# Down-projection schedule: more seven-product steps per column block, with precomputed weight sums spilled to DRAM

A Trainium2 kernel in Tile, reviewed for correctness before it was run.

## The reference

~~~python
import jax, jax.numpy as jnp
from jax import lax
import numpy as np
D_MODEL = 2048
BATCH = 1
SEQ = 256
DEPTH = 1
HEAD_DIM = 128
N_FOX = 6
N_SB = 6
N_MEM = 4
N_MEM_TOK = 256
D_FF = 5632
CONV_W = 3
BLOCK_Q = 128
N_BRANCH = 3
EPS = 1e-6
FOX_W = N_FOX * HEAD_DIM
SB_W = N_SB * HEAD_DIM
MEM_W = N_MEM * HEAD_DIM
IN_COLS = 3 * FOX_W + N_FOX + 3 * SB_W + MEM_W + N_BRANCH * D_MODEL
kernel_name = 'fox_stickbreak_memory_gated_hybrid'
def rms_norm(t, g):
    tf = t.astype(jnp.float32)
    y = tf * lax.rsqrt(jnp.mean(tf * tf, axis=-1, keepdims=True) + EPS)
    return (y * g.astype(jnp.float32)).astype(t.dtype)
def split_heads(t, n):
    b, s, _ = t.shape
    return t.reshape(b, s, n, HEAD_DIM).transpose(0, 2, 1, 3)
def merge_heads(t):
    b, h, s, d = t.shape
    return t.transpose(0, 2, 1, 3).reshape(b, s, h * d)
def to_blocks(t):
    b, h, s = t.shape[:3]
    nb = s // BLOCK_Q
    t = t.reshape((b, h, nb, BLOCK_Q) + t.shape[3:])
    return jnp.moveaxis(t, 2, 0)
def from_blocks(t):
    nb, b, h, q, d = t.shape
    return jnp.moveaxis(t, 0, 2).reshape(b, h, nb * q, d)
def forgetting_attention(q, k, v, log_f):
    s_len = q.shape[2]
    scale = HEAD_DIM ** -0.5
    c = jnp.cumsum(log_f, axis=-1)
    key_pos = jnp.arange(s_len)
    def block(args):
        q_blk, c_blk, i = args
        q_pos = i * BLOCK_Q + jnp.arange(BLOCK_Q)
        s = jnp.einsum('bhqd,bhkd->bhqk', q_blk, k).astype(jnp.float32) * scale
        s = s + c_blk[..., :, None] - c[..., None, :]
        s = jnp.where(key_pos[None, :] <= q_pos[:, None], s, -jnp.inf)
        p = jax.nn.softmax(s, axis=-1)
        return jnp.einsum('bhqk,bhkd->bhqd', p.astype(v.dtype), v)
    nb = s_len // BLOCK_Q
    out = lax.map(block, (to_blocks(q), to_blocks(c), jnp.arange(nb)))
    return from_blocks(out)
def stick_breaking_attention(q, k, v):
    s_len = q.shape[2]
    scale = HEAD_DIM ** -0.5
    key_pos = jnp.arange(s_len)
    def block(args):
        q_blk, i = args
        q_pos = i * BLOCK_Q + jnp.arange(BLOCK_Q)
        z = jnp.einsum('bhqd,bhkd->bhqk', q_blk, k).astype(jnp.float32) * scale
        before = key_pos[None, :] < q_pos[:, None]
        log_beta = jax.nn.log_sigmoid(z)
        log_1m = jnp.where(before, log_beta - z, 0.0)
        log_remain = lax.cumsum(log_1m, axis=log_1m.ndim - 1, reverse=True) - log_1m
        a = jnp.where(before, jnp.exp(log_beta + log_remain), 0.0)
        return jnp.einsum('bhqk,bhkd->bhqd', a.astype(v.dtype), v)
    nb = s_len // BLOCK_Q
    out = lax.map(block, (to_blocks(q), jnp.arange(nb)))
    return from_blocks(out)
def memory_attention(q, k, v):
    s = jnp.einsum('bhqd,bhmd->bhqm', q, k).astype(jnp.float32) * (HEAD_DIM ** -0.5)
    p = jax.nn.softmax(s, axis=-1)
    return jnp.einsum('bhqm,bhmd->bhqd', p.astype(v.dtype), v)
def causal_depthwise_conv(u, w, b):
    c = u.shape[-1]
    y = lax.conv_general_dilated(u, w[:, None, :], window_strides=(1,),
                                 padding=[(CONV_W - 1, 0)],
                                 dimension_numbers=('NWC', 'WIO', 'NWC'),
                                 feature_group_count=c)
    return y + b
def setup_inputs(seed: int = 0) -> dict:
    key = jax.random.key(seed)
    ks = jax.random.split(key, 24)
    f32 = jnp.float32
    nrm = lambda k, shape, fan_in: jax.random.normal(k, shape, f32) * (fan_in ** -0.5)
    gain = lambda k, shape: 1.0 + 0.05 * jax.random.normal(k, shape, f32)
    x = jax.random.normal(ks[0], (BATCH, SEQ, D_MODEL), f32)
    mem = jax.random.normal(ks[1], (BATCH, N_MEM_TOK, D_MODEL), f32)
    b_forget = (jnp.linspace(1.0, 6.0, N_FOX, dtype=f32)[None, :]
                + 0.1 * jax.random.normal(ks[4], (DEPTH, N_FOX), f32))
    return {
        'x': x,
        'mem': mem,
        'g_mix': gain(ks[2], (DEPTH, D_MODEL)),
        'w_in': nrm(ks[3], (DEPTH, D_MODEL, IN_COLS), D_MODEL),
        'b_forget': b_forget,
        'g_q_fox': gain(ks[5], (DEPTH, HEAD_DIM)),
        'g_k_fox': gain(ks[6], (DEPTH, HEAD_DIM)),
        'g_mem': gain(ks[7], (DEPTH, D_MODEL)),
        'w_mem_kv': nrm(ks[8], (DEPTH, D_MODEL, 2 * MEM_W), D_MODEL),
        'g_q_mem': gain(ks[9], (DEPTH, HEAD_DIM)),
        'g_k_mem': gain(ks[10], (DEPTH, HEAD_DIM)),
        'w_br_fox': nrm(ks[11], (DEPTH, FOX_W, D_MODEL), FOX_W),
        'w_br_sb': nrm(ks[12], (DEPTH, SB_W, D_MODEL), SB_W),
        'w_br_mem': nrm(ks[13], (DEPTH, MEM_W, D_MODEL), MEM_W),
        'b_gate': 0.01 * jax.random.normal(ks[14], (DEPTH, N_BRANCH, D_MODEL), f32),
        'w_out': nrm(ks[15], (DEPTH, D_MODEL, D_MODEL), D_MODEL),
        'g_ffn': gain(ks[16], (DEPTH, D_MODEL)),
        'w_up': nrm(ks[17], (DEPTH, D_MODEL, 2 * D_FF), D_MODEL),
        'conv_w': nrm(ks[18], (DEPTH, CONV_W, 2 * D_FF), CONV_W),
        'conv_b': 0.01 * jax.random.normal(ks[19], (DEPTH, 2 * D_FF), f32),
        'w_down': nrm(ks[20], (DEPTH, D_FF, D_MODEL), D_FF),
    }
def reference(x, mem, g_mix, w_in, b_forget, g_q_fox, g_k_fox, g_mem, w_mem_kv,
              g_q_mem, g_k_mem, w_br_fox, w_br_sb, w_br_mem, b_gate, w_out,
              g_ffn, w_up, conv_w, conv_b, w_down):
    b, s, _ = x.shape
    cuts = np.cumsum([FOX_W, FOX_W, FOX_W, N_FOX, SB_W, SB_W, SB_W, MEM_W]).tolist()
    for l in range(DEPTH):
        h = rms_norm(x, g_mix[l])
        proj = h @ w_in[l]
        fq, fk, fv, f_logit, sq, sk, sv, mq, gates = jnp.split(proj, cuts, axis=-1)
        qa = rms_norm(split_heads(fq, N_FOX), g_q_fox[l])
        ka = rms_norm(split_heads(fk, N_FOX), g_k_fox[l])
        va = split_heads(fv, N_FOX)
        log_f = jax.nn.log_sigmoid(f_logit.astype(jnp.float32) + b_forget[l].astype(jnp.float32))
        o_fox = merge_heads(forgetting_attention(qa, ka, va, log_f.transpose(0, 2, 1)))
        o_sb = merge_heads(stick_breaking_attention(split_heads(sq, N_SB), split_heads(sk, N_SB),
                                                    split_heads(sv, N_SB)))
        mkv = rms_norm(mem, g_mem[l]) @ w_mem_kv[l]
        mk, mv = jnp.split(mkv, 2, axis=-1)
        qm = rms_norm(split_heads(mq, N_MEM), g_q_mem[l])
        km = rms_norm(split_heads(mk, N_MEM), g_k_mem[l])
        o_mem = merge_heads(memory_attention(qm, km, split_heads(mv, N_MEM)))
        g = jax.nn.sigmoid(gates.reshape(b, s, N_BRANCH, D_MODEL) + b_gate[l])
        merged = (g[:, :, 0] * (o_fox @ w_br_fox[l])
                  + g[:, :, 1] * (o_sb @ w_br_sb[l])
                  + g[:, :, 2] * (o_mem @ w_br_mem[l]))
        x = x + merged @ w_out[l]
        h2 = rms_norm(x, g_ffn[l])
        u = causal_depthwise_conv(h2 @ w_up[l], conv_w[l], conv_b[l])
        u_gate, u_val = jnp.split(u, 2, axis=-1)
        x = x + (jax.nn.silu(u_gate) * u_val) @ w_down[l]
    return x
_drawn_inputs = setup_inputs
def setup_inputs(seed=0):
    import zlib
    import numpy as np
    out = dict(_drawn_inputs(seed))
    spreads = {}
    factors = {'g_q_fox': 6.513,
     'g_k_fox': 7.273,
     'g_mem': 8.0,
     'g_q_mem': 8.0,
     'g_k_mem': 8.0,
     'b_gate': 8.0,
     'conv_b': 29.339,
     'g_ffn': 5.923}
    for name, (base, spread) in spreads.items():
        noise = np.random.default_rng([zlib.crc32(name.encode()), seed]).standard_normal(out[name].shape)
        drawn = base * np.exp(spread * noise) if base else spread * noise
        out[name] = __import__('jax').numpy.asarray(drawn.astype(out[name].dtype))
    for name, factor in factors.items():
        out[name] = (out[name] * factor).astype(out[name].dtype)
    return out
~~~

## The kernel before

This version passed the check below.

Parts that the change does not touch are left out, as marked.

~~~python
from collections import deque
from contextlib import ExitStack
import concourse.bass as bass
import concourse.tile as tile
from concourse import mybir
from concourse.masks import make_identity
from concourse._compat import with_exitstack
F32 = mybir.dt.float32
F32R = mybir.dt.float32r
AF = mybir.ActivationFunctionType
ALU = mybir.AluOpType
AX = mybir.AxisListType
P = 128
S = 256
NT = S // P
D = 2048
KT = D // P
HD = 128
N_FOX, N_SB, N_MEM = 6, 6, 4
FOX_W, SB_W, MEM_W = N_FOX * HD, N_SB * HD, N_MEM * HD
D_FF = 5632
FT = D_FF // P
EPS = 1e-6
SCALE = HD ** -0.5
NEG = -3.0e38
C_LOGIT = 3 * FOX_W
C_SB = C_LOGIT + N_FOX
C_MQ = C_SB + 3 * SB_W
C_GATE = C_MQ + MEM_W
PIECE = 1024
WBUFS = 4
SBUFS = 4
BLOCKS = 14
WINDOW = 2
PLANS = ("eeeee" + "se" * 5 + "sse" + "s" + "eee", "e" + "se" * 3 + "sse" * 4 + "see")
AHEAD = 2
GATE_PLANS = (("e" * 8, "esesesee", "esesesee"), ("eeesesee", "esesesee", "esesesee"))
GATE_SEVENS = 3
OUT_PLANS = ("eeesesee", "eeesesee")
OUT_SEVENS = 2
NSEVEN = tuple(plan.count("s") for plan in PLANS)
@with_exitstack
def hybrid_block(
    ctx: ExitStack,
    tc: tile.TileContext,
    x: bass.AP,
    mem: bass.AP,
    g_mix: bass.AP,
    w_in: bass.AP,
    b_forget: bass.AP,
    g_q_fox: bass.AP,
    g_k_fox: bass.AP,
    g_mem: bass.AP,
# ... lines 54 to 67 left out
):
    nc = tc.nc
    nc.scalar.preload_act_table_set("natural_log_exp_and_others")
    cst = ctx.enter_context(tc.tile_pool(name="cst", bufs=1))
    wp = ctx.enter_context(tc.tile_pool(name="wp", bufs=WBUFS))
    xt_pool = ctx.enter_context(tc.tile_pool(name="xt_pool", bufs=1))
    sm = ctx.enter_context(tc.tile_pool(name="sm", bufs=4))
    idle = cst.tile([P, 384], mybir.dt.bfloat16, name="idle")
    nc.vector.memset(idle, 0.0)
    sm_pad = sm.tile([P, 160], F32, tag="pad", bufs=1, name="sm_pad")
    nc.gpsimd.memset(sm_pad, 0.0)
    ppx = ctx.enter_context(ExitStack())
    pp = ppx.enter_context(tc.tile_pool(name="pp", bufs=8, space=bass.MemoryType.PSUM))
    xrs = ctx.enter_context(ExitStack())
    xrp = xrs.enter_context(tc.tile_pool(name="xrp", bufs=1, side="right", reuse_waits="tile"))
    dram = ctx.enter_context(tc.tile_pool(name="dram", bufs=1, space=bass.MemoryType.DRAM))
    pp2 = []
    def bank(name):
        if pp2:
            return two_banks(name)[:, 0]
        return pp.tile([P, 512], F32, tag="bank", name=name)
# ... lines 89 to 95 left out
    def later(gen):
        waiting.append(gen)
    def tick():
        while waiting and len(active) < window[0]:
            active.append([waiting.popleft(), 0])
        for a in list(active):
            if a[1] > 0:
# ... lines 103 to 119 left out
    def piece(src, a, n, name):
        raw = wp.tile([P, PIECE], F32, tag="raw", name=f"raw_{name}")
        hi = wp.tile([P, PIECE], F32R, tag="hi", bufs=SBUFS, name=f"hi_{name}")
        lo = wp.tile([P, PIECE], F32R, tag="lo", bufs=SBUFS, name=f"lo_{name}")
        m = a * n
        load = nc.sync.dma_start(raw[:, :m].rearrange("p (a n) -> p a n", a=a), src)
        if pinned[0] or in_order[0]:
            tc.keep_in_program_order(load)
        pin(nc.scalar.copy(hi[:, :m], raw[:, :m]))
        pin(nc.vector.tensor_tensor(lo[:, :m], raw[:, :m], hi[:, :m].bitcast(F32), ALU.subtract))
# ... lines 130 to 133 left out
    def passes(o, xk, t, wh, wl, first, last):
# ... lines 135 to 138 left out
        nc.tensor.matmul(o, lhsT=xh, rhs=wl, start=False, stop=last)
    def product(x_of, w, nk, n0, n, name):
        ps = [bank(f"{name}_{t}") for t in range(NT)]
        wv = w.rearrange("(k p) n -> p k n", p=P)
        for k in range(0, nk, 2):
            a = min(2, nk - k)
            wh, wl = piece(wv[:, k : k + a, n0 : n0 + n], a, n, f"{name}_{k}")
            order = [(j, t) for j in range(a) for t in range(NT)]
            if k + a == nk:
# ... lines 148 to 155 left out
    def transposed(dst, src, g, k, name, between=None):
# ... lines 157 to 172 left out
        if between:
            low(0)
            between()
            high(1)
        else:
            high(1)
            low(0)
        low(1)
    ident = cst.tile([P, P], F32, name="ident")
    make_identity(nc, ident)
    xres = xrp.tile([P, NT, D], F32, name="xres")
    xv = x[0].rearrange("(t p) d -> p t d", p=P)
    mv = mem[0].rearrange("(t p) d -> p t d", p=P)
    memres = xt_pool.tile([P, NT, D], F32, tag="xt", name="memres")
    def load_rows(q, srcs, name):
        n = sum(r for _, r in srcs)
        rows = cst.tile([n, P], F32, name=f"rows_{name}")
# ... lines 190 to 194 left out
    def to_columns(rows, dst, name):
        n = rows.shape[0]
        ps = bank(f"cols_{name}")
        nc.tensor.transpose(ps[:, :n], rows, ident[:n, :n])
        pin(nc.vector.tensor_copy(dst, ps[:, :n]))
    tiles_of = lambda g: g.rearrange("(k p) -> k p", p=P)
    def mem_piece(k):
        pin(nc.sync.dma_start(memres[:, :, k * P : (k + 2) * P], mv[:, :, k * P : (k + 2) * P]))
    rows_mem = load_rows(nc.scalar, [(tiles_of(g_mem[0]), KT)], "mem")
    mem_piece(0)
    bfor = cst.tile([P, N_FOX], F32, name="bfor")
    ones = cst.tile([P, P], F32, name="ones")
    nc.gpsimd.memset(ones, 1.0)
    upto = cst.tile([P, P], F32, name="upto")
    nc.gpsimd.affine_select(
        upto, ones, pattern=[[1, P]], compare_op=ALU.is_ge, fill=0.0, base=0, channel_multiplier=-1
    )
    after = cst.tile([P, P], F32, name="after")
    nc.gpsimd.affine_select(
        after, ones, pattern=[[-1, P]], compare_op=ALU.is_gt, fill=0.0, base=0, channel_multiplier=1
    )
    qscale = cst.tile([P, 1], F32, name="qscale")
    nc.vector.memset(qscale, SCALE)
    keep_busy(7)
    gmem_c = cst.tile([P, KT], F32, name="gmem_c")
    to_columns(rows_mem, gmem_c, "mem")
    gmix_c = cst.tile([P, 2 * KT + 4], F32, name="gmix_c")
# ... lines 222 to 224 left out
    gh = cst.tile([P, 4], F32, name="gh")
    taps = cst.tile([P, 4, 2 * FT], F32, name="taps")
    def constants():
        rows_mix = load_rows(
            nc.gpsimd,
            [(tiles_of(g_mix[0]), KT), (tiles_of(g_ffn[0]), KT)]
            + [(g, 1) for g in (g_q_fox, g_k_fox, g_q_mem, g_k_mem)],
            "mix",
        )
        nc.gpsimd.dma_start(bfor, b_forget[0].partition_broadcast(P))
        taps_rows = block("taps_rows")[: 2 * FT, : 4 * P].rearrange("c (j p) -> c j p", p=P)
        nc.gpsimd.dma_start(taps_rows[:, :3], conv_w[0].rearrange("j (c p) -> c j p", p=P))
        nc.gpsimd.dma_start(taps_rows[:, 3], tiles_of(conv_b[0]))
        yield 3
        to_columns(rows_mix, gmix_c, "mix")
# ... lines 240 to 245 left out
    def rsqrt_mean(dst, ss, n, count, name):
        a = sm.tile([P, 16], F32, tag="nwa", name=f"nwa_{name}")
        t = sm.tile([P, 16], F32, tag="nwt", name=f"nwt_{name}")
        y = sm.tile([P, 16], F32, tag="nwy", name=f"nwy_{name}")
# ... lines 250 to 256 left out
    def square_part(ss, src, n, name):
        for t in range(NT):
            junk = sm.tile([P, 512], F32, tag="junk", bufs=2, name=f"junk_{name}_{t}_{n}")
# ... lines 260 to 264 left out
    def row_rstd(dst, ss, name):
        tot = sm.tile([P, NT], F32, tag="tot", name=f"tot_{name}")
        nc.vector.tensor_reduce(tot, ss, AX.X, ALU.add)
        rsqrt_mean(dst, tot, NT, D, name)
    rstd = cst.tile([P, NT], F32, name="rstd")
    rstd_m = cst.tile([P, NT], F32, name="rstd_m")
    rstd_f = cst.tile([P, NT], F32, name="rstd_f")
    ssm = cst.tile([P, NT, 4], F32, name="ssm")
    ssx = cst.tile([P, NT, 4], F32, name="ssx")
    ssf = cst.tile([P, NT, 4], F32, name="ssf")
    mix = ctx.enter_context(ExitStack())
    op = mix.enter_context(tc.tile_pool(name="op", bufs=1))
    bp = mix.enter_context(tc.tile_pool(name="bp", bufs=BLOCKS))
    gp = mix.enter_context(tc.tile_pool(name="gp", bufs=4))
    def block(name, dt=F32):
        return bp.tile([P, 1024], dt, tag="blk", name=name)
# ... lines 281 to 289 left out
    def norm_heads(ps, rs, name):
        y = plain_heads(ps, rs, name)
        ss = sm.tile([P, NT * 4], F32, tag="hss", name=f"hss_{name}")
        for t in range(NT):
            sq = sm.tile([P, 512], F32, tag="junk", bufs=2, name=f"sq_{name}_{t}")
# ... lines 295 to 298 left out
        r = sm.tile([P, NT * 4], F32, tag="hr", name=f"hr_{name}")
# ... lines 300 to 306 left out
    def heads_T(y, dst, gs, delay, name):
        yield delay
        for pr in range(2):
# ... lines 310 to 317 left out
            if gs[pr] is None:
                nc.vector.tensor_copy(out_v, ps)
            else:
                nc.vector.tensor_scalar(out_v, ps, gs[pr], None, ALU.mult)
            if pr == 0:
                yield
        issued.add(name)
    memT = op.tile([P, KT, 2 * S], F32R, tag="ot", name="memT")
    def x_piece(k):
        pin(nc.sync.dma_start(xres[:, :, k * P : (k + 2) * P], xv[:, :, k * P : (k + 2) * P]))
    def x_squares():
        for j in range(4):
# ... lines 330 to 351 left out
    for k in range(KT):
# ... lines 353 to 363 left out
        elif 6 <= k < 14:
            x_piece(2 * (k - 6))
        kv_part(k, 0, *kvp.pop((k, 0)))
        if k == 3:
            later(constants())
# ... lines 369 to 372 left out
        if k == 9:
            row_rstd(rstd_m, ssm, "m")
            xT = xt_pool.tile([P, KT, 2 * S], F32R, tag="xt", name="xT")
        if k >= 9:
            transposed(xT, xres, gmix, 2 * (k - 9), "xT")
        kv_part(k, 1, *kvp.pop((k, 1)))
        tick()
    pinned[0] = False
# ... lines 381 to 388 left out
    later(heads_T(y, kmT, (gh[:, 3:4], gh[:, 3:4]), 2, "mk"))
    proj = lambda n0, n, name: product(lambda k: xT[:, k], w_in[0], KT, n0, n, name)
    oT = op.tile([P, N_FOX + N_SB + N_MEM, 2 * S], F32R, tag="ot", name="oT")
    def softmax_rows(dst, src, name):
        nm = sm.tile([P, 1], F32, tag="nm", name=f"nm_{name}")
        nc.vector.tensor_reduce(nm, src, AX.X, ALU.max, negate=True)
        rs = sm.tile([P, 1], F32, tag="rs", name=f"rs_{name}")
# ... lines 396 to 409 left out
    gxp = gx.enter_context(tc.tile_pool(name="gx", bufs=1, side="right", reuse_waits="tile"))
    rbc = cst.tile([P, S], F32, name="rbc")
    nrstd = cst.tile([P, NT], F32, name="nrstd")
    FS3, FS1, FS2, FS4 = range(4)
    xf = [gxp.tile([P, 4, 2, P], F32R, name=f"xf{p}") for p in range(GATE_SEVENS)]
    def x_forms(p):
        flat = xT[:, 2 * p : 2 * p + 3].rearrange("p k s -> p (k s)").bitcast(F32)
        v = flat[:, :1024].rearrange("p (k l t q) -> p k l t q", k=2, l=2, t=NT)
        d = sm.tile([P, 512], F32, tag="junk", bufs=2, name=f"xd_{p}").rearrange("p (f l q) -> p f l q", f=2, l=2)
# ... lines 419 to 460 left out
    for c in range(3):
# ... lines 462 to 465 left out
        y = norm_heads(ps, rstd, f"f{c}")
        gs = [gh[:, 0:1] if 4 * c + 2 * pr < N_FOX else gh[:, 1:2] for pr in range(2)]
        if c == 0:
            for h in range(N_MEM):
# ... lines 470 to 477 left out
    fl = cst.tile([P, NT, N_FOX], F32, name="fl")
# ... lines 479 to 483 left out
    lf = cst.tile([P, NT, N_FOX], F32, name="lf")
    ab = cst.tile([P, NT, N_FOX], F32, name="ab")
    cq = cst.tile([P, NT, N_FOX], F32, name="cq")
# ... lines 487 to 499 left out
    def fox_head(h):
        yield from until("sums", "f0", "f1", "f2")
        q, k = qk[h // 4][:, h % 4], qk[(N_FOX + h) // 4][:, (N_FOX + h) % 4]
        b = block(f"fx_{h}")
# ... lines 504 to 509 left out
        A = bank(f"fa_{h}")
        B = bank(f"fb_{h}")
# ... lines 512 to 516 left out
        for i, sp in enumerate((B[:, :P], A[:, S:])):
            nk = (i + 1) * P
            nc.vector.scalar_tensor_tensor(s[i], sp, cq[:, i, h : h + 1], ck[:, :nk], ALU.add, ALU.subtract)
            nc.gpsimd.affine_select(
                s[i][:, nk - P :], s[i][:, nk - P :], pattern=[[-1, P]], compare_op=ALU.is_ge,
                fill=NEG, base=0, channel_multiplier=1,
# ... lines 523 to 537 left out
    for c in range(3):
        ps = proj(C_SB + c * 512, 512, f"s{c}")
        qs[c] = heads_of(block(f"qk_sb{c}"))
        y = plain_heads(ps, rstd, f"s{c}")
        gs = [qscale if 4 * c + 2 * pr < N_SB else None for pr in range(2)]
        later(heads_T(y, qs[c], gs, 0, f"s{c}"))
    W3 = 3 * P
    def diagonal(a):
        for c in (0, S):
            nc.gpsimd.affine_select(
                a[:, c : c + P], a[:, c : c + P], pattern=[[1, P]], compare_op=ALU.is_gt,
                fill=0.0, base=0, channel_multiplier=-1,
            )
    def sb_head(h):
# ... lines 552 to 555 left out
        Z = bank(f"z_{h}")
# ... lines 557 to 605 left out
    def load_1k(src, name):
        at = ring[0][turns[0] % len(ring[0])]
        turns[0] += 1
        if at == "w":
            raw = wp.tile([P, PIECE], F32, tag="raw", name=name)
        elif at == "g":
            raw = gxp.tile([P, PIECE], F32, tag="more", name=name)
        else:
            raw = block(name)
        keep(nc.sync.dma_start(raw, src))
        return raw
    def halves(src, name):
        n = src.shape[1]
        hi = wp.tile([P, PIECE], F32R, tag="hi", bufs=SBUFS, name=f"hi_{name}")
        lo = wp.tile([P, PIECE], F32R, tag="lo", bufs=SBUFS, name=f"lo_{name}")
# ... lines 621 to 631 left out
    def by_eight(p, src, X, name, first, last, A):
# ... lines 633 to 637 left out
        def use(k):
            def run():
                if first and k == 2 * p:
                    X.extend(bank(f"{name}_x{i}") for i in range(4))
                for t in range(NT):
                    for n in range(2):
                        triple(X[2 * t + n], A(k, t), w[k][n], first and k == 2 * p)
            return run
        def close():
            for t in range(NT):
                for n in range(2):
                    for k in (2 * p, 2 * p + 1):
                        triple(X[2 * t + n], A(k, t), w[k][n], last=k == 2 * p + 1)
        k0, k1 = 2 * p, 2 * p + 1
        return [(make(k0), (lambda: None) if last else use(k0)), (make(k1), close if last else use(k1))]
    def by_seven(p, src, X, Y, name, first, last, A, F):
        k0, k1 = 2 * p, 2 * p + 1
        w, raw = {}, {}
        add = lambda o, i: keep(nc.vector.tensor_tensor(o, o, i, ALU.add))
        def p0():
            raw[0] = load_1k(src(k0), f"raw_{name}_{k0}")
            (w["00"],) = halves(raw[0][:, :512], f"{name}_{k0}")
        def p1():
            raw[1] = load_1k(src(k1), f"raw_{name}_{k1}")
# ... lines 662 to 670 left out
        def u0():
            if first:
                Y.extend(bank(f"{name}_y{i}") for i in range(4))
            triple(Y[0], A(k0, 0), w["00"], first, last)
        def u1():
            triple(X[0], A(k1, 0), w["10"])
# ... lines 677 to 686 left out
    def behind(n, do):
        todo_at.setdefault(n, []).append(do)
    def gate_block(nn, b, plan, alone):
        name = f"g{nn}_{b}"
        src = lambda k: wv_in[:, k, C_GATE + b * D + nn * PIECE : C_GATE + b * D + (nn + 1) * PIECE]
        X, Y, bgs, gs = [], [], [], []
        s, ns = 0, plan.count("s")
# ... lines 694 to 698 left out
        def bias():
            for n in range(2):
                n0 = nn * PIECE + n * 512
                bg = gp.tile([P, 512], F32, tag="bg", name=f"bg_{name}_{n}")
                keep(nc.sync.dma_start(bg, b_gate[0, b, n0 : n0 + 512].partition_broadcast(P)))
                bgs.append(bg)
        def gather():
            gs.extend(rows_of(block(f"{name}_{n}")) for n in range(2))
            e, f = (sm.tile([P, 512], F32, tag="junk", bufs=2, name=f"{c}_{name}") for c in "ef")
# ... lines 708 to 718 left out
        def evict():
            if not ns:
                gs.extend(rows_of(block(f"{name}_{n}")) for n in range(2))
            for t in range(NT):
                for n in range(2):
                    stt(gs[n][:, t], X[2 * t + n], rs(t), gs[n][:, t] if ns else bgs[n], ALU.add)
            gates[nn, b] = gs
        def curve(n):
            g = gates[nn, b][n]
            pin(nc.scalar.activation(g, g, AF.Sigmoid))
        for i, c in enumerate(plan):
            if c == "s":
                g_steps.extend(by_seven(s, src, X, Y, name, s == 0, s == ns - 1, x_of, xf_of))
                s += 1
                if s == ns:
                    behind(len(g_steps) - 1, lambda: later(gather()))
            else:
                g_steps.extend(by_eight(straight.pop(0), src, X, name, i == 0, i == len(plan) - 1, x_of))
            if i == 0:
                behind(len(g_steps) - 1, bias)
        assert not straight
        end = len(g_steps) - 1
        behind(end, finish)
        behind(end if alone else end + 1, evict)
        for n in range(2):
            behind(end if alone else end + (5 if ns else 13) + n, lambda n=n: curve(n))
    def run_gates():
        for prep, _ in g_steps[:AHEAD]:
            prep()
        for i, (_, use) in enumerate(g_steps):
            if i + AHEAD < len(g_steps):
                g_steps[i + AHEAD][0]()
            use()
            for f in todo_at.pop(i, []):
                f()
            tick()
# ... lines 755 to 760 left out
    def merged_fixed(acc, n):
        yield 2
        tps = []
        for pr in range(2):
            mT[2 * n + pr] = block(f"mT_{n}_{pr}", F32R).rearrange("p (j s) -> p j s", j=2)
            tps.append(bank(f"mt_{n}_{pr}"))
            for j in range(2):
                for t in range(NT):
# ... lines 769 to 798 left out
    for nn in range(2):
        for b in range(3):
            gate_block(nn, b, GATE_PLANS[nn][b], b == 2)
            if nn == 0 and b == 0:
                behind(len(g_steps) - 1, first_pin)
                behind(len(g_steps) - 1, more_raws)
        run_gates()
        pinned[0] = False
        if nn == 1:
            gx.close()
            xrs2 = ctx.enter_context(ExitStack())
            xrp2 = xrs2.enter_context(tc.tile_pool(name="xrp2", bufs=1, side="right", reuse_waits="tile"))
            xres = xrp2.tile([P, NT, D], F32, name="xagain")
            again = [slice(n * 512, (n + 1) * 512) for n in range(4)]
        for n in range(2 * nn, 2 * nn + 2):
            n0 = n * 512
            gate = [gates[nn, b][n % 2] for b in range(3)]
            acc = rows_of(block(f"acc_{n}"))
            for i, (w, k0, nk, b) in enumerate(branches):
                if nn == 1 and again:
                    c = again.pop(0)
                    nc.gpsimd.dma_start(xres[:, :, c], xv[:, :, c])
                if n == 2 and 0 < i <= OUT_SEVENS:
                    m_forms(i - 1)
                ps = product(lambda k: oT[:, k0 + k], w[0], nk, n0, 512, f"b{n}_{b}")
                for t in range(NT):
                    g = gate[b]
                    if i == 0:
                        nc.vector.tensor_tensor(acc[:, t], g[:, t], ps[t], ALU.mult)
                    else:
                        nc.vector.tensor_tensor(g[:, t], g[:, t], ps[t], ALU.mult)
                        nc.vector.tensor_tensor(acc[:, t], acc[:, t], g[:, t], ALU.add)
            later(merged_T(acc, n) if n % 2 == 0 else merged_fixed(acc, n))
    hT = xt_pool.tile([P, KT, 2 * S], F32R, tag="xt", name="hT")
    rb = sm.tile([P, 512], F32, tag="junk", bufs=2, name="rb")[:, :S].rearrange("p (t s) -> p t s", t=NT)
# ... lines 834 to 849 left out
    xkeep = [dram.tile([P, NT, 512], F32, name=f"xkeep{n}") for n in range(4)]
# ... lines 851 to 856 left out
    def out_block(nn, plan):
        name = f"o{nn}"
        src = lambda k: wv_out[:, k, nn * PIECE : (nn + 1) * PIECE]
        X, Y = [], []
        s, ns = 0, plan.count("s")
        straight = list(range(ns, KT // 2))
        xr = lambda t, n: xres[:, t, nn * PIECE + n * 512 : nn * PIECE + (n + 1) * 512]
        tt = lambda o, a, b, op=ALU.add: keep(nc.vector.tensor_tensor(o, a, b, op))
        e, f = [], []
        def part(j):
            if j == 0:
                e.append(sm.tile([P, 512], F32, tag="junk", bufs=2, name=f"e_{name}"))
                f.append(sm.tile([P, 512], F32, tag="junk", bufs=2, name=f"f_{name}"))
# ... lines 870 to 872 left out
            elif j == 1:
                tt(f[0], e[0], Y[2])
                tt(e[0], e[0], Y[3])
                tt(xr(0, 1), xr(0, 1), f[0], ALU.subtract)
            else:
                tt(xr(1, 0), xr(1, 0), e[0])
                tt(e[0], e[0], Y[2])
                tt(xr(1, 1), xr(1, 1), e[0], ALU.subtract)
        def results():
# ... lines 882 to 884 left out
            for n in range(2 * nn, 2 * nn + 2):
                nc.gpsimd.dma_start(xkeep[n], xres[:, :, n * 512 : (n + 1) * 512])
                later(hidden_T(n))
        for i, c in enumerate(plan):
            if c == "s":
                g_steps.extend(by_seven(s, src, X, Y, name, s == 0, s == ns - 1, m_of, mf_of))
                s += 1
                if s == ns:
                    for j in range(3):
                        behind(len(g_steps) - 1 + j, lambda j=j: part(j))
            else:
                g_steps.extend(by_eight(straight.pop(0), src, X, name, i == 0, i == len(plan) - 1, m_of))
        assert not straight
        behind(len(g_steps) - 1 if nn else len(g_steps), results)
    ring[0], turns[0] = "wbwbwbw", 0
    for nn in range(2):
# ... lines 901 to 907 left out
    pp2.append(pp2x.enter_context(tc.tile_pool(name="pp2", bufs=4, space=bass.MemoryType.PSUM, reuse_waits="tile")))
    def two_banks(name):
        return pp2[0].tile([P, 2, 512], F32, tag="pair", name=name)
    ff = ctx.enter_context(tc.tile_pool(name="ff", bufs=1, reuse_waits="tile"))
    aT = ff.tile([P, FT, 2 * S], F32R, name="aT")
    side = ctx.enter_context(ExitStack())
    uv = ctx.enter_context(ExitStack())
    upv = w_up[0].rearrange("(k p) n -> p k n", p=P)
    dv = w_down[0].rearrange("(k p) n -> p k n", p=P)
    cps, ys = [], {}
    def conv_pool():
        assert not waiting and not active
        xrs2.close()
        sp = side.enter_context(tc.tile_pool(name="sp", bufs=2, reuse_waits="tile"))
        cp = uv.enter_context(tc.tile_pool(name="cp", bufs=4, side="right", reuse_waits="tile"))
        us = [cp.tile([P, 2, S + 2], F32, bufs=1, name=f"u{i}") for i in range(2)]
# ... lines 924 to 926 left out
    def scratch(name):
        return sm.tile([P, 512], F32, tag="junk", bufs=2, name=name).rearrange("p (i s) -> p i s", i=2)
    def conv(ps, f, s):
        cp, us, _ = cps
        u = us[f // 2 % 2]
        taps_of = lambda j, i: taps[:, j, s * FT + f + i : s * FT + f + i + 1]
        tail = f >= FT - 4 and s == 1
        cr = scratch(f"cr_{f}_{s}")
        nc.scalar.copy(cr, ps[:, :, S:])
# ... lines 936 to 939 left out
        y = cp.tile([P, 2, S], F32, tag="y", name=f"y_{f}_{s}")
# ... lines 941 to 949 left out
        if s == 0:
            nc.scalar.activation(y, y, AF.Silu)
            ys[f] = y
        else:
            g = ys.pop(f)
            nc.vector.tensor_tensor(g, g, y, ALU.mult)
            if tail:
                yield
            a = aT[:, f : f + 2]
            nc.scalar.copy(a[:, :, :S], g)
            if tail:
                yield
            nc.vector.tensor_tensor(a[:, :, S:], g, a[:, :, :S].bitcast(F32), ALU.subtract)
            ended.append(f)
    ended = []
    made = {}
    asked = [(0, p) for p in range(NSEVEN[0])] + [(1, p) for p in range(NSEVEN[1])]
    def weight_sums(nb, p):
        n0 = nb * PIECE
        r = [
            cps[2].tile([P, 2, 512], F32, tag=f"r{j}", bufs=1 + j, name=f"r{j}_{nb}_{p}") for j in range(2)
        ]
        for j, n in ((0, 1), (0, 0), (1, 1), (1, 0)):
            tc.keep_in_program_order(
                nc.sync.dma_start(r[j][:, n], dv[:, 2 * p + j, n0 + n * 512 : n0 + (n + 1) * 512])
            )
            yield 1
        yield 1
        add = lambda o, i: tc.keep_in_program_order(nc.vector.tensor_tensor(o, o, i, ALU.add))
        add(r[0][:, 0], r[0][:, 1])
        yield 1
        add(r[1][:, 1], r[0][:, 0])
        add(r[1][:, 0], r[1][:, 1])
        T = dram.tile([P, PIECE], F32, name=f"T_{nb}_{p}")
        made[nb, p] = T
        yield 2
        nc.gpsimd.dma_start(T, r[1].rearrange("p b n -> p (b n)"))
    adding = []
    def add_on():
        for a in list(adding):
            if a[1] > 1:
                a[1] -= 1
                continue
            try:
                a[1] = next(a[0])
            except StopIteration:
                adding.remove(a)
    for f0 in range(0, FT, 4):
        for s in range(2):
            pairs = [two_banks(f"u{f0 + i}_{s}") for i in (0, 2)]
            c0 = s * D_FF + f0 * P
            if asked and f0 // 2 + s > 0:
                adding.append([weight_sums(*asked.pop(0)), 0])
            for k in range(0, KT, 2):
                hi, lo = piece(upv[:, k : k + 2, c0 : c0 + 512], 2, 512, f"u{f0}_{s}_{k}")
                for j in range(2):
                    first, last = k + j == 0, k + j == KT - 1
                    for i, part in ((0, hi), (1, hi), (0, lo), (1, lo), (2, hi), (3, hi), (2, lo), (3, lo)):
                        ps = pairs[i // 2][:, i % 2]
                        c = slice(i * P, (i + 1) * P)
                        if part is hi:
                            nc.tensor.matmul(ps, lhsT=hi[:, j, c], rhs=hT[:, k + j, :], start=first, stop=False)
                        else:
                            nc.tensor.matmul(ps[:, :S], lhsT=lo[:, j, c], rhs=hT[:, k + j, :S], start=False, stop=last)
                add_on()
                tick()
            if not cps:
                conv_pool()
            for i in (0, 2):
                later(conv(pairs[i // 2], f0 + i, s))
    assert not asked
    while adding:
        add_on()
    dn = []
    def down_pool():
        if not dn:
            assert len(cps) == 3 and len(ended) == FT // 2
            uv.close()
            side.close()
            dn.append(ctx.enter_context(tc.tile_pool(name="dn", bufs=4, side="right", reuse_waits="tile")))
        return dn[0]
    keep = tc.keep_in_program_order
    ov = out[0].rearrange("(t p) d -> p t d", p=P)
    FS3, FS1, FS2, FS4 = range(4)
    sf = xt_pool.tile([P, 10, 3, 2, P], F32R, tag="xt", name="sf")
# ... lines 1035 to 1044 left out
    def forms(p):
        flat = aT[:, 2 * p : 2 * p + 3].rearrange("p k s -> p (k s)").bitcast(F32)
        v = flat[:, :1024].rearrange("p (k l t q) -> p k l t q", k=2, l=2, t=NT)
        d = sm.tile([P, 512], F32, tag="junk", bufs=2, name=f"fd_{p}").rearrange("p (f l q) -> p f l q", f=2, l=2)
        r = down_pool().tile([P, 512], F32, tag="fr", bufs=1, name=f"fr_{p}").rearrange("p (f q) -> p f q", f=4)
# ... lines 1050 to 1056 left out
        keep(nc.vector.scalar_tensor_tensor(r[:, FS2], r[:, FS1], -1.0, g[:, 0], ALU.mult, ALU.subtract))
        keep(tt(r[:, FS4], r[:, FS2], g[:, 1], ALU.add))
        yield
        to = sf[:, p] if p < 10 else form_of(p, slice(0, 3))
        last = form_of(p, FS4)
        keep(nc.scalar.copy(to[:, :, 0], r[:, :3]))
        keep(nc.scalar.copy(last[:, 0], r[:, FS4]))
        yield
        keep(tt(to[:, :, 1], r[:, :3], to[:, :, 0].bitcast(F32), ALU.subtract))
        keep(tt(last[:, 1], r[:, FS4], last[:, 0].bitcast(F32), ALU.subtract))
    turn = [0]
    def buffer(name):
        turn[0] += 1
        if turn[0] > 10 and turn[0] % 3 == 0:
            return down_pool().tile([P, PIECE], F32, tag="more", bufs=2, name=name)
        return wp.tile([P, PIECE], F32, tag="raw", name=name)
    def load(src, name):
        raw = buffer(f"raw_{name}")
        keep(nc.sync.dma_start(raw, src))
        return raw
    def parts(src, name):
        n = src.shape[1]
        hi = wp.tile([P, PIECE], F32R, tag="hi", bufs=SBUFS, name=f"hi_{name}")
        lo = wp.tile([P, PIECE], F32R, tag="lo", bufs=SBUFS, name=f"lo_{name}")
        keep(nc.scalar.copy(hi[:, :n], src))
        keep(nc.vector.tensor_tensor(lo[:, :n], src, hi[:, :n].bitcast(F32), ALU.subtract))
        return [(hi[:, i : i + 512], lo[:, i : i + 512]) for i in range(0, n, 512)]
    def three(o, ah, al, w, first=False, last=False):
        nc.tensor.matmul(o, lhsT=ah, rhs=w[0], start=first, stop=False)
        nc.tensor.matmul(o, lhsT=al, rhs=w[0], start=False, stop=False)
        nc.tensor.matmul(o, lhsT=ah, rhs=w[1], start=False, stop=last)
    def a_of(k, t):
        a = aT[:, k]
        return a[:, t * P : (t + 1) * P], a[:, S + t * P : S + (t + 1) * P]
    def f_of(p, f):
        to = form_of(p, f)
        return to[:, 0], to[:, 1]
    steps = []
    def eight(p, n0, X, first, last):
        w = {}
        def make(k):
            def prep():
                w[k] = parts(load(dv[:, k, n0 : n0 + PIECE], f"d{n0}_{k}"), f"d{n0}_{k}")
            return prep
        def use(k):
            def run():
                for t in range(NT):
                    for n in range(2):
                        three(X()[t][n], *a_of(k, t), w[k][n], first and k == 2 * p)
            return run
        def close():
            for t in range(NT):
                for n in range(2):
                    for k in (2 * p, 2 * p + 1):
                        three(X()[t][n], *a_of(k, t), w[k][n], last=k == 2 * p + 1)
        k0, k1 = 2 * p, 2 * p + 1
        steps.append((make(k0), (lambda: None) if last else use(k0)))
        steps.append((make(k1), close if last else use(k1)))
    def seven(p, n0, X, Y, first, last):
        k0, k1 = 2 * p, 2 * p + 1
        name = f"{n0}_{p}"
        w, raw = {}, {}
        def p0():
            raw[0] = load(dv[:, k0, n0 : n0 + PIECE], f"s{n0}_{k0}")
            (w["00"],) = parts(raw[0][:, :512], f"s{n0}_{k0}")
        def p1():
            raw[1] = load(dv[:, k1, n0 : n0 + PIECE], f"s{n0}_{k1}")
            w["10"], w["11"] = parts(raw[1], f"s{n0}_{k1}")
        def p2():
            raw[2] = load(made[n0 // PIECE, p], f"t{name}")
            raw[3] = down_pool().tile([P, PIECE], F32, tag="t13", bufs=2, name=f"t13_{name}")
            keep(nc.vector.tensor_tensor(raw[3][:, :512], raw[0][:, :512], raw[0][:, 512:], ALU.add))
            keep(nc.vector.tensor_tensor(raw[3][:, 512:], raw[0][:, 512:], raw[1][:, 512:], ALU.add))
            w["T4"], w["T2"] = parts(raw[2], f"t42_{name}")
        def p3():
            w["T1"], w["T3"] = parts(raw[3], f"t13_{name}")
        def u0():
            three(Y()[0], *a_of(k0, 0), w["00"], first, last)
        def u1():
            three(X()[0][0], *a_of(k1, 0), w["10"])
            three(X()[0][1], *f_of(p, FS4), w["11"])
        def u2():
            three(Y()[1], *f_of(p, FS2), w["T2"], first, last)
            three(X()[1][0], *a_of(k1, 1), w["T4"])
        def u3():
            three(Y()[2], *f_of(p, FS1), w["T1"], first, last)
            three(Y()[3], *f_of(p, FS3), w["T3"], first, last)
        steps.extend(((p0, u0), (p1, u1), (p2, u2), (p3, u3)))
    xrows = {}
    def residual(nb):
        for t in range(NT):
            for n in range(2):
                xrows[nb, t, n] = down_pool().tile([P, 512], F32, tag="xr", name=f"xr_{nb}_{t}_{n}")
                nc.gpsimd.dma_start(xrows[nb, t, n], xkeep[2 * nb + n][:, t])
    def gather(nb, Y):
        yield 2
        xr = lambda t, n: xrows[nb, t, n]
        e, f = (sm.tile([P, 512], F32, tag="junk", bufs=2, name=f"{c}_{nb}") for c in "ef")
# ... lines 1155 to 1167 left out
    def start(nb):
# ... lines 1169 to 1171 left out
        else:
            pp2x.close()
            pp3 = ctx.enter_context(tc.tile_pool(name="pp3", bufs=8, space=bass.MemoryType.PSUM, reuse_waits="tile"))
            b = [pp3.tile([P, 512], F32, tag="bank", name=f"d{nb}_{i}") for i in range(8)]
# ... lines 1176 to 1178 left out
    def results(nb):
        for t in range(NT):
            for n in range(2):
                parts_ = 2 if (nb, t, n) == (1, 1, 1) else 1
                for i in range(parts_):
                    w = 512 // parts_
                    oc = slice(i * w, (i + 1) * w)
                    xc = slice(nb * PIECE + n * 512 + i * w, nb * PIECE + n * 512 + (i + 1) * w)
                    xr = xrows[nb, t, n][:, oc]
                    keep(nc.vector.tensor_tensor(xr, xr, banks[nb][0][t][n][:, oc], ALU.add))
                    (nc.scalar if nb else nc.gpsimd).dma_start(ov[:, t, xc], xr)
    formed = 0
    after_step = {}
    def at(n, do):
        after_step.setdefault(n, []).append(do)
    for nb, plan in enumerate(PLANS):
        n0 = nb * PIECE
        ns, s = plan.count("s"), 0
        X, Y = (lambda nb=nb: banks[nb][0]), (lambda nb=nb: banks[nb][1])
        straight = list(range(FT // 2 - 1, ns - 1, -1)) if nb else list(range(ns, FT // 2))
        n_done = 0
        if nb == 0:
            at(-1, lambda: start(0))
        for i, c in enumerate(plan):
            if c == "s":
                seven(s, n0, X, Y, s == 0, s == ns - 1)
                s += 1
                if s == ns:
                    at(len(steps) - 1, lambda nb=nb: later(gather(nb, banks[nb][1])))
            else:
                eight(straight.pop(0), n0, X, i == 0, i == len(plan) - 1)
                n_done += 1
                if n_done == 4:
                    at(len(steps) - 1, lambda nb=nb: residual(nb))
                if formed < ns and n_done >= 4 - 2 * nb:
                    at(len(steps) - 2, lambda p=formed: later(forms(p)))
                    formed += 1
        assert s == ns and not straight and formed >= ns
        at(len(steps) - 1, finish)
        at(len(steps) - 1, lambda nb=nb: results(nb))
        if nb == 0:
            at(len(steps) - 1, lambda: start(1))
    window[0] = 4
    for f in after_step.pop(-1):
        f()
    for prep, _ in steps[:AHEAD]:
        prep()
    for i, (_, use) in enumerate(steps):
        if i + AHEAD < len(steps):
            steps[i + AHEAD][0]()
        use()
        todo = after_step.pop(i, [])
        for f in todo:
            f()
        tick()
    finish()
_INS = [
# ... lines 1236 to 1238 left out
_OUTS = [((1, 256, 2048), 'float32')]
def kernel(**inputs):
# ... lines 1241 to 1247 left out
    for name in _INS:
        a = _np.ascontiguousarray(inputs[name])
        arrays[f"in_{name}_dram"] = a
        args.append(nc.dram_tensor(f"in_{name}_dram", a.shape, _mybir.dt.from_np(a.dtype), kind="ExternalInput").ap())
    for i, (shape, dtype) in enumerate(_OUTS):
        dt = _mybir.dt.from_np(_np.dtype(dtype))
        args.append(nc.dram_tensor(f"out_{i}_dram", shape, dt, kind="ExternalOutput").ap())
# ... lines 1255 to 1260 left out
~~~

## The change

The down projection trades more of its ordinary eight-product pairs for seven-product pairs, 9 and 14 instead of 8 and 12 in the two column blocks, to save matmuls. To keep VectorE from becoming the limit, the up-projection phase now also forms the T1 and T3 weight sums for the pairs in `ALL_FOUR` and stores them in DRAM next to T4 and T2. The down phase then loads those sums instead of adding them, and fetches only half of the first weight row block. The preparation jobs start at an even pace, one every seven ticks, so that all 23 finish within the up projection.

~~~diff
--- before.py
+++ after.py
@@ -31,9 +31,10 @@
 WBUFS = 4
 SBUFS = 4
 BLOCKS = 14
 WINDOW = 2
-PLANS = ("eeeee" + "se" * 5 + "sse" + "s" + "eee", "e" + "se" * 3 + "sse" * 4 + "see")
+PLANS = ("eeeee" + "se" * 2 + "sse" * 3 + "s" + "eee", "e" + "sse" * 7)
+ALL_FOUR = {(0, 0), (0, 1), (0, 2), (0, 3)} | {(1, p) for p in range(9)}
 AHEAD = 2
 GATE_PLANS = (("e" * 8, "esesesee", "esesesee"), ("eeesesee", "esesesee", "esesesee"))
 GATE_SEVENS = 3
 OUT_PLANS = ("eeesesee", "eeesesee")
@@ -968,24 +969,28 @@
         n0 = nb * PIECE
         r = [
             cps[2].tile([P, 2, 512], F32, tag=f"r{j}", bufs=1 + j, name=f"r{j}_{nb}_{p}") for j in range(2)
         ]
-        for j, n in ((0, 1), (0, 0), (1, 1), (1, 0)):
+        for j, n in ((1, 1), (1, 0), (0, 1), (0, 0)):
             tc.keep_in_program_order(
                 nc.sync.dma_start(r[j][:, n], dv[:, 2 * p + j, n0 + n * 512 : n0 + (n + 1) * 512])
             )
             yield 1
         yield 1
         add = lambda o, i: tc.keep_in_program_order(nc.vector.tensor_tensor(o, o, i, ALU.add))
+        four = (nb, p) in ALL_FOUR
         add(r[0][:, 0], r[0][:, 1])
+        if four:
+            add(r[0][:, 1], r[1][:, 1])
         yield 1
         add(r[1][:, 1], r[0][:, 0])
         add(r[1][:, 0], r[1][:, 1])
-        T = dram.tile([P, PIECE], F32, name=f"T_{nb}_{p}")
-        made[nb, p] = T
-        yield 2
-        nc.gpsimd.dma_start(T, r[1].rearrange("p b n -> p (b n)"))
-    adding = []
+        made[nb, p] = [dram.tile([P, PIECE], F32, name=f"T{j}_{nb}_{p}") for j in range(1 + four)]
+        if four:
+            nc.gpsimd.dma_start(made[nb, p][1], r[0].rearrange("p b n -> p (b n)"))
+        yield 1
+        nc.gpsimd.dma_start(made[nb, p][0], r[1].rearrange("p b n -> p (b n)"))
+    adding, n_ticks = [], [0]
     def add_on():
         for a in list(adding):
             if a[1] > 1:
                 a[1] -= 1
@@ -997,10 +1002,8 @@
     for f0 in range(0, FT, 4):
         for s in range(2):
             pairs = [two_banks(f"u{f0 + i}_{s}") for i in (0, 2)]
             c0 = s * D_FF + f0 * P
-            if asked and f0 // 2 + s > 0:
-                adding.append([weight_sums(*asked.pop(0)), 0])
             for k in range(0, KT, 2):
                 hi, lo = piece(upv[:, k : k + 2, c0 : c0 + 512], 2, 512, f"u{f0}_{s}_{k}")
                 for j in range(2):
                     first, last = k + j == 0, k + j == KT - 1
@@ -1010,8 +1013,11 @@
                         if part is hi:
                             nc.tensor.matmul(ps, lhsT=hi[:, j, c], rhs=hT[:, k + j, :], start=first, stop=False)
                         else:
                             nc.tensor.matmul(ps[:, :S], lhsT=lo[:, j, c], rhs=hT[:, k + j, :S], start=False, stop=last)
+                n_ticks[0] += 1
+                if asked and n_ticks[0] > 8 and n_ticks[0] % 7 == 2:
+                    adding.append([weight_sums(*asked.pop(0)), 0])
                 add_on()
                 tick()
             if not cps:
                 conv_pool()
@@ -1071,9 +1077,9 @@
             return down_pool().tile([P, PIECE], F32, tag="more", bufs=2, name=name)
         return wp.tile([P, PIECE], F32, tag="raw", name=name)
     def load(src, name):
         raw = buffer(f"raw_{name}")
-        keep(nc.sync.dma_start(raw, src))
+        keep(nc.sync.dma_start(raw[:, : src.shape[1]], src))
         return raw
     def parts(src, name):
         n = src.shape[1]
         hi = wp.tile([P, PIECE], F32R, tag="hi", bufs=SBUFS, name=f"hi_{name}")
@@ -1115,19 +1121,24 @@
     def seven(p, n0, X, Y, first, last):
         k0, k1 = 2 * p, 2 * p + 1
         name = f"{n0}_{p}"
         w, raw = {}, {}
+        four = (n0 // PIECE, p) in ALL_FOUR
         def p0():
-            raw[0] = load(dv[:, k0, n0 : n0 + PIECE], f"s{n0}_{k0}")
+            n = 512 if four else PIECE
+            raw[0] = load(dv[:, k0, n0 : n0 + n], f"s{n0}_{k0}")
             (w["00"],) = parts(raw[0][:, :512], f"s{n0}_{k0}")
         def p1():
             raw[1] = load(dv[:, k1, n0 : n0 + PIECE], f"s{n0}_{k1}")
             w["10"], w["11"] = parts(raw[1], f"s{n0}_{k1}")
         def p2():
-            raw[2] = load(made[n0 // PIECE, p], f"t{name}")
+            raw[2] = load(made[n0 // PIECE, p][0], f"t{name}")
             raw[3] = down_pool().tile([P, PIECE], F32, tag="t13", bufs=2, name=f"t13_{name}")
-            keep(nc.vector.tensor_tensor(raw[3][:, :512], raw[0][:, :512], raw[0][:, 512:], ALU.add))
-            keep(nc.vector.tensor_tensor(raw[3][:, 512:], raw[0][:, 512:], raw[1][:, 512:], ALU.add))
+            if four:
+                keep(nc.sync.dma_start(raw[3], made[n0 // PIECE, p][1]))
+            else:
+                keep(nc.vector.tensor_tensor(raw[3][:, :512], raw[0][:, :512], raw[0][:, 512:], ALU.add))
+                keep(nc.vector.tensor_tensor(raw[3][:, 512:], raw[0][:, 512:], raw[1][:, 512:], ALU.add))
             w["T4"], w["T2"] = parts(raw[2], f"t42_{name}")
         def p3():
             w["T1"], w["T3"] = parts(raw[3], f"t13_{name}")
         def u0():
~~~

## The check

The check is the build for the chip, then a run in the instruction-level simulator with its race detector on. The run must end, and the outputs must be finite and agree with the reference within bounds. The ways it can end:

A. it passes
B. a data race: two accesses to the same memory (SBUF, PSUM or DRAM) that nothing orders, a PSUM bank conflict among them
C. a semaphore race: a wait that different increments can meet, or an increment or clear that is not ordered with a wait and can change what the wait sees
D. deadlock or hang: instructions wait on each other for ever, whether the build finds the cycle, the simulator stops, or the run times out
E. NaN or inf turns up in an output or on the way
F. wrong values: finite, but they differ from the reference by more than the check allows
G. a read of memory that was never written or still holds another tile's data, or an access out of bounds
H. the build refuses the kernel: no space, an operand or instruction that the hardware rules do not allow, or a check of the builder such as low-precision accumulation
I. the chip stops the program with an error

## The review, before the run

**Weight-sum arithmetic.** `r[0]` holds W00, W01 and `r[1]` holds W10, W11.
- `add(r[0][:, 0], r[0][:, 1])` gives T1.
- With `four`, `add(r[0][:, 1], r[1][:, 1])` gives W01+W11 = T3, while `r[1][:, 1]` is still W11.
- T2 = W11+T1 and T4 = W10+T2 follow.
- The stored orders [T1,T3] and [T4,T2] match how `p3` and `p2` unpack them. Safe.

**Pacing.** The up phase has 11·2·8 = 176 ticks. Jobs start at ticks 9, 16, …, 163, which is 23 jobs, equal to 9+14. `conv_pool` runs after tick 8, so `cps[2]` exists. A job takes 8 calls, so the last ends at tick 170. Safe.

**`r0` with one buffer.** The next job first writes `r[0]` on its third call. The earlier job's T1/T3 store was issued three ticks before that. Tile makes the load wait for the store, and nothing on that path waits for the load. No cycle.

**DRAM tiles.** Names are unique, as with `xkeep{n}`. Store and load are tracked as before.

**Half load.** `raw[:, : src.shape[1]]` writes 512 columns. With `four`, only `raw[0][:, :512]` is read. `raw[3]` is filled whole by the DMA. Safe.

**Slots and PSUM.** No tag or buffer count changes. At most four `hi`/`lo` tiles are live around `close`, which equals `SBUFS`. Each plan still begins and ends in `e`, so the start and stop flags of X hold. The pair counts are 13+9 and 8+14, each 22.

**Activation forms: the least trusted place.** `seven(s, …)` reads `f_of(p, …)` with p = s. The forms are queued only in the `e` branch, one per `e`, by `if formed < ns and n_done >= 4 - 2 * nb`. That loop is unchanged while the plan became denser in `s`. Tracing block 0, `eeeee se se sse sse sse s eee`:
- e4 queues form 0 and e5 queues form 1; then s0.
- e6 queues form 2; then s1.
- e7 queues form 3; then s2, s3.
- e8 queues form 4; then s4, **s5**. Form 5 has not been queued.
- e9 queues form 5; then **s6, s7** need forms 6 and 7.
- e10 queues form 6; then **s8** needs form 8.
- e11 and e12 queue forms 7 and 8.

In the old plan, s5 and s6 came after e10 (form 6), and s7 after e11 (form 7), so every form came in time. The new plan breaks this for p = 5 to 8. The guard `assert s == ns and not straight and formed >= ns` compares only totals. Here 9 ≥ 9, so the build goes through.

For s5, `u1` reads FS4 through `form_of`, whose home is in lines not shown. `u2` reads `f_of(p, FS2)`, which for p < 10 lies in `sf[:, 5]`, and no instruction has written it. Tile orders accesses in the order they are traced. The matmul therefore gets no dependency on the later `forms(5)`; that write merely waits behind the read.

`sf` shares the single `xt` slot with `hT`. `hT` takes 16·512·4 = 32 KiB per partition, and `sf[:, 5]` covers bytes 15360–18431 of the slot. Those bytes still hold `hT`, so the simulator refuses the read. Without that refusal the result would be finite and wrong. It is not a race, because the old `hT` writes are long ordered before this read.

Block 1 is fine. Forms 9 to 13 come at e2 to e6, ahead of s9 to s13.

Chances: A 4%, B 2%, C 1%, D 3%, E 2%, F 9%, G 75%, H 3%, I 1%.

Forecast: G

## The result

The version read memory that it had not written, or went out of bounds.

~~~text
RuntimeError: Attempt to read data for sbuf tensor sf_11535 (id: 1870) accessed memory that's potentially conflicting with
  - hT_5805 (line 833, id: 993)
~~~

## The repair

A later version passed the same check. Against the failing version:

~~~diff
--- before.py
+++ after.py
@@ -26,20 +26,20 @@
 C_LOGIT = 3 * FOX_W
 C_SB = C_LOGIT + N_FOX
 C_MQ = C_SB + 3 * SB_W
 C_GATE = C_MQ + MEM_W
 PIECE = 1024
 WBUFS = 4
 SBUFS = 4
 BLOCKS = 14
 WINDOW = 2
-PLANS = ("eeeee" + "se" * 2 + "sse" * 3 + "s" + "eee", "e" + "sse" * 7)
-ALL_FOUR = {(0, 0), (0, 1), (0, 2), (0, 3)} | {(1, p) for p in range(9)}
+PLANS = ("eeeee" + "se" * 5 + "sse" + "s" + "eee", "e" + "sse" * 4 + "ssse" + "sssee")
+ALL_FOUR = {(1, p) for p in range(4, 14)}
 AHEAD = 2
 GATE_PLANS = (("e" * 8, "esesesee", "esesesee"), ("eeesesee", "esesesee", "esesesee"))
 GATE_SEVENS = 3
 OUT_PLANS = ("eeesesee", "eeesesee")
 OUT_SEVENS = 2
 NSEVEN = tuple(plan.count("s") for plan in PLANS)
 @with_exitstack
 def hybrid_block(
     ctx: ExitStack,
@@ -1215,19 +1215,19 @@
                 seven(s, n0, X, Y, s == 0, s == ns - 1)
                 s += 1
                 if s == ns:
                     at(len(steps) - 1, lambda nb=nb: later(gather(nb, banks[nb][1])))
             else:
                 eight(straight.pop(0), n0, X, i == 0, i == len(plan) - 1)
                 n_done += 1
                 if n_done == 4:
                     at(len(steps) - 1, lambda nb=nb: residual(nb))
-                if formed < ns and n_done >= 4 - 2 * nb:
+                if formed < ns and n_done >= 4 - 3 * nb:
                     at(len(steps) - 2, lambda p=formed: later(forms(p)))
                     formed += 1
         assert s == ns and not straight and formed >= ns
         at(len(steps) - 1, finish)
         at(len(steps) - 1, lambda nb=nb: results(nb))
         if nb == 0:
             at(len(steps) - 1, lambda: start(1))
     window[0] = 4
     for f in after_step.pop(-1):
~~~

## Which parts matter

Each of these was run through the same check:

- only the part of the repair at lines 35 to 36 (from `PLANS = ("eeeee" + "se" * 2 + "sse" * 3 + "s" + "eee", "e" + "sse" * 7`) of the failing version: gave wrong values ("output 0 (1, 256, 2048): relative error 3.025e-01 (under 2e-2 is asked for); farthest at (0, 154, 1497): 59.09288787841797 for -17.14630126953125")
- only the part of the repair at lines 1224 to 1224 (from `if formed < ns and n_done >= 4 - 2 * nb:`) of the failing version: read memory that it had not written, or went out of bounds, as before

## Why

**The fault.** A seven-product pair reads activation forms made elsewhere. `seven(s, n0, X, Y, s == 0, s == ns - 1)` uses the forms of p = s. Those forms are queued only in the `e` branch, one per `e`, by `if formed < ns and n_done >= 4 - 2 * nb:`. The change made the plan denser in `s` and left that rule alone.

Block 0 of the failing plan runs e1–e5, s0, e6, s1, e7, s2, s3, e8, s4, s5, e9, s6, s7, e10, s8, e11–e13. Form 0 is queued at e4, so form j is queued at e(j+4). Form 4 is queued at e8, before s4. Form 5 is queued at e9, after s5. Forms 6, 7 and 8 come at e10, e11 and e12, after the pairs that need them. So s0 to s4 are served, and s5 to s8 run before their forms exist.

In the version before, s7 came after e11, the `e` that queues form 7. Every form arrived in time, the last one just barely.

**How the message arises.** Tile orders accesses as they are traced. The matmuls of s5 are traced before `forms(5)` writes, so they have no dependency on that write. `to = sf[:, p] if p < 10` puts three of the four forms of p = 5 in `sf`. At 3·2·128·4 = 3072 bytes per p, they lie at bytes 15360–18431 of the slot. `sf` and `hT` both use tag `xt` of a pool with one buffer, and `hT` fills 32768 bytes. The unwritten part of `sf` therefore still holds `hT`, which is the pair of tensors the message names.

By trace order, the first `sf` read of this kind is FS2 in `u2` of s5. The message gives no slice, and `form_of` is not printed, so that last step is inferred.

**The repair, as the runs of parts show.** Two lines matter: `PLANS` and the threshold.
- `PLANS` restores the old block 0 plan. With that part alone, the refused read is gone, but the values are wrong.
- The new block 1 plan puts s13 before e7. At threshold 2, block 1 starts from form 8 at e2 and queues form 13 only at e7. s13 is the one early pair. Column 1497, the farthest element, lies in block 1, which fits.
- `4 - 3 * nb` makes the threshold 1, so forms 8 to 13 are queued at e1 to e6. s11, s12 and s13 follow e6, so form 13 is in time.
- The threshold alone changes nothing for nb = 0, and the same failure was reported.

Together they cure the order and do not merely silence the check. The threshold is needed because the restored block 0 plan leaves block 1 to start at form 8, and the new block 1 plan puts s13 before e7. By the same count, the old block 0 plan with `"e" + "sse" * 7` and the old threshold would also be in time (not run).

By the code, the new `ALL_FOUR` set has no bearing on this. It selects where T1 and T3 come from and how much of the first weight row block is loaded, and touches no activation form. It was changed in the same part as `PLANS`, and no run separates the two.

The assertion `formed >= ns` is unchanged and still compares totals, so another dense plan could pass it.

**Not settled.** The runs do not show which bytes the early s13 read. For p ≥ 10 the home is in `form_of`. That read was not refused, so the bytes had some readable content.

## On a chip

It would do harm: the matmuls of s5 to s8 that read `sf` would multiply leftover `hT` values by the weight sums and add the products into the output of block 0, with nothing in the code to stop them. This rests on the code's trace order and the shared `xt` slot; no chip run is shown. The run with only the plan restored, in which s13 by the code also reads early, gave finite values with a relative error of 3.025e-01.

## The review in hindsight

The review was right. The deciding step was to write out block 0 and number the `e` and `s` entries against `formed`: "e8 queues form 4; then s4, **s5**. Form 5 has not been queued." It then saw that the assertion "compares only totals", and that the slot's earlier tenant was `hT`, the tensor the tool named.

One step leaves part of its ground unsaid. "`u2` reads `f_of(p, FS2)`, which for p < 10 lies in `sf[:, 5]`" takes the place of the write (`to = sf[:, p] if p < 10`) for the place of the read, which goes through `form_of` in lines left out. The version before passed with the same functions, which supports taking the two places as one. The message bears out the tensor, though not the slice.

"Block 1 is fine" holds for the failing plan. The repair's block 1 plan, which starts from form 8 and places s13 earlier, needed the same count done again.

## What to carry to other kernels

When a schedule string decides both who consumes a tile and who produces it, number the entries and check for each consumer that its producer is traced earlier; equal totals at the end prove nothing about the order. Do this again for every new plan: by the count, the repair's plan for the other block breaks the same rule unless the threshold moves too. A framework that orders accesses by trace order cannot repair a read placed before its write. Such a read may be refused by a checker, or may give NaN or finite wrong values, depending on what the bytes hold.
